# A change to a kernel

A Trainium2 kernel in raw Bass for eight cores. Each change is traced through the code before it is run; then its result is given, and at the end why.

## The inputs

From the reference program:

~~~python
D_MODEL = 1024
BATCH = 16
SEQ = 2048
DEPTH = 2
DEC_BATCH = 128
DEC_SEQ = 8
HEAD_DIM = 64
N_HEADS = D_MODEL // 128
KV_HEADS = N_HEADS // 4
Q_W = N_HEADS * HEAD_DIM
KV_W = KV_HEADS * HEAD_DIM
WINDOW = 128
CHUNK = 128
GM_GROUPS = 4
GM_W = D_MODEL // 2
GM_GW = GM_W // GM_GROUPS
SC_W = D_MODEL // 2
CONV_W = 3
D_FF = 2816
N_BRANCH = 3
IN_COLS = Q_W + 2 * KV_W + 2 * GM_W + 3 * SC_W
ALPHA = (2.0 * DEPTH) ** 0.25
BETA = (8.0 * DEPTH) ** -0.25
LN_EPS = 1e-5
def setup_inputs(seed: int = 0) -> dict:
    key = jax.random.key(seed)
    ks = iter(jax.random.split(key, 32))
    def nrm(shape, scale):
        return jax.random.normal(next(ks), shape, jnp.float32) * scale
    L, D = DEPTH, D_MODEL
    return {
        "x_prompt": nrm((BATCH, SEQ, D), 1.0),
        "x_sample": nrm((DEC_BATCH, DEC_SEQ, D), 1.0),
        "cache_k_win": nrm((L, DEC_BATCH, WINDOW, KV_HEADS, HEAD_DIM), 1.0),
        "cache_v_win": nrm((L, DEC_BATCH, WINDOW, KV_HEADS, HEAD_DIM), 1.0),
        "state_mixconv": nrm((L, DEC_BATCH, CONV_W - 1, SC_W), 1.0),
        "state_ffnconv": nrm((L, DEC_BATCH, CONV_W - 1, 2 * D_FF), 1.0),
        "w_in": nrm((L, D, IN_COLS), D ** -0.5),
        "w_gate": nrm((L, D, N_BRANCH * D), D ** -0.5),
        "b_gate": nrm((L, N_BRANCH * D), 0.1),
        "gmlp_ln_g": 1.0 + nrm((L, GM_W), 0.1),
        "gmlp_ln_b": nrm((L, GM_W), 0.1),
        "gmlp_ws": nrm((L, GM_GROUPS, CHUNK, CHUNK), CHUNK ** -0.5),
        "gmlp_bs": 1.0 + nrm((L, GM_GROUPS, CHUNK), 0.1),
        "mixconv_w": nrm((L, CONV_W, SC_W), CONV_W ** -0.5),
        "attn_sinks": nrm((L, N_HEADS), 0.5),
        "p_attn": nrm((L, Q_W, D), BETA * Q_W ** -0.5),
        "p_gmlp": nrm((L, GM_W, D), BETA * GM_W ** -0.5),
        "p_conv": nrm((L, SC_W, D), BETA * SC_W ** -0.5),
        "w_o": nrm((L, D, D), BETA * D ** -0.5),
        "ln1_g": 1.0 + nrm((L, D), 0.1),
        "ln1_b": nrm((L, D), 0.1),
        "w_up": nrm((L, D, 2 * D_FF), D ** -0.5),
        "ffn_conv_w": nrm((L, CONV_W, 2 * D_FF), CONV_W ** -0.5),
        "ffn_conv_b": nrm((L, 2 * D_FF), 0.02),
        "w_down": nrm((L, D_FF, D), BETA * D_FF ** -0.5),
        "ln2_g": 1.0 + nrm((L, D), 0.1),
        "ln2_b": nrm((L, D), 0.1),
    }
~~~

## The kernel

This version passes the check below. Parts that the changes do not touch are left out, as marked.

~~~python
import numpy as np
from contextlib import ExitStack
import concourse.bass as bass
import concourse.mybir as mybir
from concourse.bass_utils import run_bass_kernel_spmd
F32 = mybir.dt.float32
BF16 = mybir.dt.bfloat16
AF = mybir.ActivationFunctionType
ALU = mybir.AluOpType
D = 1024
DFF = 2816
NUP = 44
L = 2
# ... lines 14 to 28 left out
    def inc(self, *event):
        self.n += self.step
        assert not self.final or self.table[event] == self.n, event
        self.table[event] = self.n
        return self.sem, self.step
    def after(self, *event):
        if self.final:
            return self.sem, self.table[event]
        return self.sem, self.step
# ... lines 38 to 45 left out
    def wait_ge(self, sem, value):
        if self.seen.get(sem.name, 0) < value:
            self.e.wait_ge(sem, value)
            self.seen[sem.name] = value
class Group:
    def __init__(self, gi, kind, b, g, ngrp):
        self.gi, self.kind, self.b, self.g = gi, kind, b, g
        self.prompt = kind == 'p'
        self.nt = 8 if self.prompt else 1
        self.halves = [(0, 512), (512, 512)] if self.prompt else [(0, 128)]
        self.nh = len(self.halves)
# ... lines 57 to 59 left out
def mixer_steps(nt, prompt):
# ... lines 61 to 63 left out
    proj.append(('mc', 0))
    att = []
    if prompt:
        for t in range(nt + 2):
            if t < nt:
                att.append(('score', t))
            if 0 <= t - 1 < nt:
                att.append(('pv', t - 1))
            if 0 <= t - 2 < nt:
                att.append(('tr', t - 2))
    else:
        att.append(('sample', 0))
    out = []
    while proj or att:
        if proj:
            out.append(proj.pop(0))
# ... lines 80 to 92 stand in the diff
    if nt == 1:
        return [(j, which, 0) for j in range(hf * 11, hf * 11 + 11) for which in 'ag']
    late = [(j, which, 1) for j in range(4) for which in 'ag'] if hf == 0 else []
    out = late + [(j, which, h) for j in range(11 if hf else 4, hf * 11 + 10) for which in 'ag' for h in range(2)]
    return out + [(hf * 11 + 10, which, h) for h in range(2) for which in 'ag']
def early(i):
    return i // 2, 'ag'[i % 2], 0
# ... lines 100 to 114 stand in the diff
        self.ngrp = seqlen // 1024
        self.table, self.final = table, final
        self.bank_of = table.setdefault('bank_of', {})
        self.nc = bass.Bass("TRN2", target_bir_lowering=False, dynamic_dma_scratch_size=4096)
        self.groups = []
        for b in range(nseq):
            for g in range(self.ngrp):
                self.groups.append(Group(len(self.groups), 'p', b, g, self.ngrp))
        self.groups.append(Group(len(self.groups), 's', 0, 0, 1))
# ... lines 124 to 170 left out
    def alloc(self, es):
# ... lines 172 to 174 left out
        self.x_tok = sb("x_tok", [128, 8, D], F32)
# ... lines 176 to 184 left out
        self.lnbc = sb("lnbc", [128, 2, 1024], F32)
# ... lines 186 to 215 left out
        self.dve_done = count("dve_done")
        self.pool_done = count("pool_done")
# ... lines 218 to 225 left out
        self.xT_in = [count("xT_in%d" % t, 16) for t in range(8)]
# ... lines 227 to 239 left out
    def make_pieces(self):
        self.pieces = []
        for grp in self.groups:
            for l in range(L):
                first = len(self.pieces)
                def add(parts, pe_event):
                    nel = max(off + k * n for (off, (k, n), _) in parts)
                    self.pieces.append(dict(parts=parts, l=l, pidx=len(self.pieces) - first, nel=nel,
                                            fresh=grp.gi == 0, pe_event=pe_event))
                def win(c0, n):
                    return [(0, (8, n), self.w_in[l, :, c0:c0 + n].rearrange("(k p) c -> p k c", p=128))]
                gi = grp.gi
                add(win(C_Q, 512), ('q', gi, l, 3, grp.nh - 1))
                add(win(C_K, 256), ('v', gi, l, grp.nt - 1))
                add(win(C_GU, 512), ('gu', gi, l, 3))
                add(win(C_GV, 512), ('gv', gi, l, grp.nt - 1))
                add(win(C_SB, 512), ('sb', gi, l, 3))
                end = ('mc', gi, l) if grp.state_out else ('sh', gi, l, 3)
                add(win(C_SC, 512), end)
                add(win(C_SH, 512), end)
                for dp in range(4):
                    for i in range(3):
                        c0 = i * 1024 + dp * 256
                        add([(0, (8, 256), self.w_gate[l, :, c0:c0 + 256].rearrange("(k p) c -> p k c", p=128)),
                             (2048, (4, 256), self.p_br[i][l, :, dp * 256:(dp + 1) * 256].rearrange("(k p) c -> p k c", p=128))],
                            ('br', gi, l, dp, i, 1))
                for ch in range(2):
                    add([(0, (8, 512), self.w_o[l, :, ch * 512:(ch + 1) * 512].rearrange("(k p) c -> p k c", p=128))],
                        ('wo', gi, l, grp.nt - 1))
                for hf in range(2):
                    for (j0, nj) in UP_PIECES[hf]:
                        n = nj * 128
                        end = ('us', gi, l, j0, 'g') if grp.state_out else ('up', gi, l, j0 + nj - 1, 'g', grp.nh - 1)
                        add([(0, (8, n), self.w_up[l, :, j0 * 128:j0 * 128 + n].rearrange("(k p) c -> p k c", p=128)),
# ... lines 274 to 284 left out
    def p_fcb(self, l, col):
        return self.prm[:, l, 36 + col:36 + col + 1]
    def p_fcw(self, l, k, col):
        return self.prm[:, l, 80 + k * 44 + col:80 + k * 44 + col + 1]
# ... lines 289 to 294 stand in the diff
        i = (j % 3) * 4 + (2 if which == 'g' else 0) + h
        return self.tf[:, i, :] if i < 8 else self.macc[:, i - 8, :]
    def tensor(self, e):
        w = Waits(e)
# ... lines 299 to 302 left out
        def take(reader, *tile, banks=1):
            used[0] += used[0] % banks
            b = used[0] % 8
            used[0] += banks
            for i in range(b, b + banks):
                if freed[i] is not None:
                    w.wait_ge(*freed[i])
                freed[i] = reader
            self.bank_of[tile] = b
            return pb[:, b, :] if banks == 1 else pb[:, b:b + 2, :].rearrange("p a b -> p (a b)")
        w.wait_ge(*pool.after('identf'))
        for l in range(L):
            w.wait_ge(*self.prm_in.after(l, 4))
            st = self.tf[:, l, :]
            p = take(dve.after('prm', l), 'prm', l)
            e.transpose(p[:, 0:80], st[0:80, 0:128], self.identf[0:80, 0:80])
            e.transpose(p[:, 80:208], st[0:128, 128:256], self.identf[:])
            e.transpose(p[:, 208:212], st[0:4, 256:384], self.identf[0:4, 0:4]).then_inc(*pe.inc('prm', l))
        def gmlp_prep(grp, l):
# ... lines 322 to 326 left out
            p = take(dve.after('wst', gi, l), 'wst', gi, l)
# ... lines 328 to 331 left out
        def build_xT(grp, n, t):
            w.wait_ge(*self.xT_in[t].after(grp.gi, n))
        def half_major(grp, h, wv, c0, *ev):
            h0, cols = grp.halves[h]
            p = take(self.end_of_use(*ev, h), *ev, h)
            for kc in range(8):
                r = e.matmul(p[:, 0:cols], lhsT=wv[:, kc, c0:c0 + 128], rhs=xT[:, kc, h0:h0 + cols],
                             start=(kc == 0), stop=(kc == 7))
            r.then_inc(*pe.inc(*ev, h))
        def feature_major(grp, n, wv, c0, nk, src, event, readers):
            ps = []
            for h in range(grp.nh):
                ps.append(take(readers[h], *event, h))
            for kc in range(nk):
                for h, (h0, cols) in enumerate(grp.halves):
                    r = e.matmul(ps[h][:, 0:cols], lhsT=wv[:, kc, c0:c0 + 128], rhs=src(kc, h0, cols),
# ... lines 348 to 356 left out
        def gmlp_block(grp, l, t):
# ... lines 358 to 363 left out
            u, c0 = 12 + t // 2, (t % 2) * 512
            p = take(dve.after('sv', gi, l, t), 'gm', gi, l, t)
            for g in range(4):
                r = e.matmul(p[:, g * 128:(g + 1) * 128], lhsT=ar[:, u, c0 + g * 128:c0 + (g + 1) * 128],
                             rhs=self.wst[:, g, :], start=True, stop=True)
            r.then_inc(*pe.inc('gm', gi, l, t))
        def cache_prep(grp, l):
            gi = grp.gi
            w.wait_ge(*self.k_cache_in.after(gi, l, 3))
            for q4 in range(4):
                p = take(act.after('kcT', gi, l, q4), 'kcT', gi, l, q4)
                for j in range(4):
                    r = e.transpose(p[:, j * 128:(j + 1) * 128], self.ckst[:, q4 * 4 + j, :], self.identf[:])
                r.then_inc(*pe.inc('kcT', gi, l, q4))
        def mixer(grp, l):
            gi, nt, nh = grp.gi, grp.nt, grp.nh
# ... lines 380 to 387 stand in the diff
                if what == 'q':
                    w.wait_ge(*self.w_in_slot[n % NSLOT].after(n))
                    half_major(grp, half, wq, (i % 4) * 128, 'q', gi, l, i % 4)
                elif what == 'k':
                    w.wait_ge(*self.w_in_slot[(n + 1) % NSLOT].after(n + 1))
                    half_major(grp, half, wkv, 0, 'k', gi, l)
                else:
# ... lines 395 to 398 left out
                    p = take(end_of_use, 'v', gi, l, i)
# ... lines 400 to 402 left out
            for what, i in mixer_steps(nt, grp.prompt):
                if what == 'gu':
                    w.wait_ge(*self.w_in_slot[n_gu % NSLOT].after(n_gu))
                    feature_major(grp, n_gu, self.wview(n_gu, 0, 8, 512), i * 128, 8, from_x, ('gu', gi, l, i),
                                  [act.after('gu', gi, l, i, h) for h in range(nh)])
                elif what == 'gv':
                    w.wait_ge(*self.w_in_slot[n_gv % NSLOT].after(n_gv))
                    p = take(dve.after('gv_g', gi, l, i), 'gv', gi, l, i)
# ... lines 411 to 413 left out
                elif what == 'sb':
                    w.wait_ge(*self.w_in_slot[n_sb % NSLOT].after(n_sb))
                    feature_major(grp, n_sb, self.wview(n_sb, 0, 8, 512), i * 128, 8, from_x, ('sb', gi, l, i),
                                  [act.after('sb', gi, l, i, h) for h in range(nh)])
# ... lines 418 to 421 left out
                elif what == 'sc':
                    if i == 0 and not grp.prompt:
                        w.wait_ge(*self.smix_in.after(gi, l))
                        p = take(dve.after('u_past', gi, l), 'smix', gi, l)
# ... lines 426 to 429 left out
                    feature_major(grp, n_sc, self.wview(n_sc, 0, 8, 512), i * 128, 8, from_x, ('sc', gi, l, i),
                                  [act.after('sc', gi, l, i, h) for h in range(nh)])
                elif what == 'sh':
                    w.wait_ge(*self.w_in_slot[n_sh % NSLOT].after(n_sh))
                    feature_major(grp, n_sh, self.wview(n_sh, 0, 8, 512), i * 128, 8, from_x, ('sh', gi, l, i),
                                  [dve.after('u', gi, l, i, h) for h in range(nh)])
                elif what == 'mc' and grp.state_out:
                    pc = take(act.after('mc_c', gi, l), 'mc_c', gi, l)
                    ph = take(dve.after('mc', gi, l), 'mc_h', gi, l)
                    token_major(pc, 512, nt - 1, self.wview(n_sc, 0, 8, 512))
                    token_major(ph, 512, nt - 1, self.wview(n_sh, 0, 8, 512)).then_inc(*pe.inc('mc', gi, l))
                elif what == 'score':
                    w.wait_ge(*act.after('k', gi, l, nh - 1))
                    if not grp.first:
                        w.wait_ge(*dve.after('v_carry_in', gi, l))
                    for gI in range(2):
                        for c in ([1] if grp.first and i == 0 else [0, 1]):
                            p = take(act.after('exp', gi, l, i, gI, c), 'score', gi, l, i, gI, c)
# ... lines 448 to 451 left out
                elif what == 'pv':
                    w.wait_ge(*dve.after('v', gi, l, i))
                    w.wait_ge(*dve.after('prob', gi, l, i, 1, 1))
                    ps = [take(dve.after('attn', gi, l, i, gI), 'pv', gi, l, i, gI) for gI in range(2)]
# ... lines 456 to 463 left out
                elif what == 'tr':
                    attn_tr(grp, l, i)
                elif what == 'sample':
                    attention_sample(grp, l)
        def attn_tr(grp, l, t):
            gi = grp.gi
            w.wait_ge(*dve.after('attn', gi, l, t, 1))
            p = take(act.after('attnT', gi, l, t), 'attnT', gi, l, t)[:].bitcast(BF16)
# ... lines 472 to 474 left out
        def attention_sample(grp, l):
# ... lines 476 to 478 left out
            for gI in range(2):
                lo, hi = gI * 64, (gI + 1) * 64
                p = take(act.after('exp0', gi, l, gI), 'score0', gi, l, gI)
# ... lines 482 to 487 left out
            ps = [take(act.after('o0', gi, l, hq, 1), 'pv0', gi, l, hq) for hq in range(2)]
# ... lines 489 to 495 left out
            for gI in range(2):
                lo, hi = gI * 64, (gI + 1) * 64
                p = take(act.after('exp', gi, l, 0, gI, 1), 'score', gi, l, 0, gI, 1)
# ... lines 499 to 503 left out
            ps = [take(dve.after('attn', gi, l, 0, gI), 'pv', gi, l, 0, gI) for gI in range(2)]
# ... lines 505 to 512 left out
        def sample_ffn_prep(grp, l):
            gi = grp.gi
            for q in range(11):
                w.wait_ge(*self.sffn_in[q % 2].after(gi, l, q))
                p = take(dve.after('stT', gi, l, q), 'stT', gi, l, q)
# ... lines 518 to 520 left out
        def merge(grp, l):
            gi, nt, nh = grp.gi, grp.nt, grp.nh
            n = self.piece(gi, l, 7)
            for dp in range(4):
                for i in range(3):
# ... lines 526 to 528 left out
                    for d2 in range(2):
                        ev = (gi, l, dp, i, d2)
                        feature_major(grp, n, wg, d2 * 128, 8, from_x, ('gate',) + ev, [act.after('gate', *ev, h) for h in range(nh)])
                        if i == 0:
                            w.wait_ge(*act.after('attnT', gi, l, nt - 1))
                        elif i == 1:
                            w.wait_ge(*dve.after('gm', gi, l, nt - 1))
                        else:
                            w.wait_ge(*dve.after('conv', gi, l, 3, nh - 1))
                        feature_major(grp, n, wp, d2 * 128, 4, lambda kc, h0, cols: ar[:, i * 4 + kc, h0:h0 + cols],
                                      ('br',) + ev, [dve.after('gated', *ev, h) for h in range(nh)])
                    n += 1
        def wo(grp, l):
            gi, nt = grp.gi, grp.nt
            n = self.piece(gi, l, 19)
            w.wait_ge(*dve.after('merged', gi, l, 6, grp.nh - 1))
# ... lines 545 to 547 left out
            for t in range(nt):
                p = take(dve.after('x1', gi, l, t), 'wo', gi, l, t, banks=2)
# ... lines 550 to 552 left out
                for ch, kc in order:
                    if kc == 7:
                        w.wait_ge(*dve.after('merged', gi, l, 7, grp.nh - 1))
# ... lines 556 to 558 left out
        def ffn(grp, l):
            gi, nt, nh = grp.gi, grp.nt, grp.nh
            n = self.piece(gi, l, 21)
            def up(j, which, h):
                k, (j0, nj) = next((k, pc) for k, pc in enumerate(UP_PIECES[0] + UP_PIECES[1]) if pc[0] <= j < pc[0] + pc[1])
                w.wait_ge(*self.w_in_slot[(n + k) % NSLOT].after(n + k))
                for t in range(4 * h, min(4 * h + 4, nt)):
                    build_xT(grp, 2 * l + 1, t)
                wv = self.wview(n + k, 0 if which == 'a' else 8 * nj * 128, 8, nj * 128)
                half_major(grp, h, wv, (j - j0) * 128, 'up', gi, l, j, which)
                if grp.state_out and (j, which, h) == (j0 + nj - 1, 'g', nh - 1):
                    for part in 'ag':
                        p = take(act.after('us', gi, l, j0, part), 'us', gi, l, j0, part)
                        wv = self.wview(n + k, 0 if part == 'a' else 8 * nj * 128, 8, nj * 128)
                        token_major(p, nj * 128, nt - 1, wv).then_inc(*pe.inc('us', gi, l, j0, part))
            def down(p, hf, t, js):
                for ch in range(2):
                    for jl in js:
                        r = e.matmul(p[:, ch * 512:(ch + 1) * 512], lhsT=ar[:, 11 + jl, t * 128:(t + 1) * 128],
                                     rhs=ar[:, jl, ch * 512:(ch + 1) * 512], start=(jl == 0), stop=(jl == 10))
# ... lines 579 to 601 stand in the diff
                gmlp_prep(grp, 0)
            for l in range(L):
                if not grp.prompt:
                    cache_prep(grp, l)
                mixer(grp, l)
# ... lines 607 to 620 left out
    def scalar(self, e):
# ... lines 622 to 628 left out
            return self.pb[:, b:b + 2, :].rearrange("p a b -> p (a b)")
        for i in range(4):
            w.wait_ge(*self.const_in.after('sinks'))
            e.activation(self.E[:, i, :], tf[:, 2 * i:2 * i + 2, :].rearrange("p a b -> p (a b)"), AF.Exp).then_inc(*act.inc('E', i))
        e.activation(self.esink[:], self.esink[:], AF.Exp).then_inc(*act.inc('esink'))
# ... lines 634 to 639 stand in the diff
            gi = grp.gi
            w.wait_ge(*pool.after('ln', gi, n, t, 'out'))
            if t >= 4:
# ... lines 643 to 650 stand in the diff
                scale_x(grp, n, t)
            elif what == 'c':
                cast_x(grp, n, t)
        def evict(grp, unit, *ev):
# ... lines 655 to 657 left out
        def root(*ev):
            w.wait_ge(*dve.after(*ev, 'var'))
            st = self.lnst[:, ev[-1] % 4, :]
            e.activation(st[:, 14:15], st[:, 13:14], AF.Sqrt, bias=EPS, scale=1.0).then_inc(*act.inc(*ev, 'std'))
        def mixer(grp, l):
# ... lines 663 to 671 left out
            for what, i in qkv_order(nt, True, l == 0):
# ... lines 673 to 677 left out
                elif what == 'k':
# ... lines 679 to 685 left out
                elif what != 'v':
# ... lines 687 to 693 left out
            for what, i in mixer_steps(nt, grp.prompt):
                if what == 'gu':
                    evict(grp, 4 + i, 'gu', gi, l, i)
                elif what == 'gv':
# ... lines 698 to 701 left out
                elif what == 'sb':
                    evict(grp, 8 + i, 'sb', gi, l, i)
                elif what == 'sc':
# ... lines 705 to 709 left out
                elif what == 'mc' and grp.state_out:
# ... lines 711 to 713 left out
                elif what == 'score':
# ... lines 715 to 721 left out
                elif what == 'tr':
                    attn_tr(grp, l, i)
                elif what == 'sample':
# ... lines 725 to 744 left out
        def merge(grp, l):
# ... lines 746 to 748 left out
            for dp in range(4):
                for i in range(3):
                    for d2 in range(2):
                        ev = (gi, l, dp, i, d2)
                        w.wait_ge(*pe.after('gate', *ev))
                        for h, (h0, cols) in enumerate(grp.halves):
# ... lines 755 to 757 left out
                                         bias=self.p_bg(l, i * 8 + dp * 2 + d2), scale=1.0).then_inc(*act.inc('gate', *ev, h))
                            order.append((*ev, h))
                            k += 1
        def ffn(grp, l):
# ... lines 762 to 768 stand in the diff
                    w.wait_ge(*pool.after('edge1', gi, l, j, 'g', h))
                else:
                    w.wait_ge(*dve.after('tap0', gi, l, j, 'g', h))
                if not grp.prompt:
# ... lines 773 to 779 stand in the diff
                w.wait_ge(*pe.after('up', gi, l, j, which, h))
                p = ps('up', gi, l, j, which, h)
                if j >= 3:
                    w.wait_ge(*pool.after('h', gi, l, j - 3, h))
                elif j == 2 and nxt:
                    w.wait_ge(*pe.after('wst', nxt[0].gi, nxt[1]))
                    if not nxt[0].prompt:
                        w.wait_ge(*dve.after('gbias', nxt[0].gi, nxt[1]))
                e.activation(self.ff_slot(j, which, h)[:, 0:cols], p[:, 0:cols], AF.Identity,
                             bias=self.p_fcb(l, col), scale=w2).then_inc(*act.inc('tap2', gi, l, j, which, h))
                if grp.prompt and not (grp.last and h == 1):
                    if h == 1 and not grp.first:
                        w.wait_ge(*pool.after('edge1', gi, l, j, which, 0))
                    elif h == 0 and not grp.first:
                        w.wait_ge(*pool.after('edge1', gi - 1, l, j, which, 1))
                    edge = self.upc[:, l, col, (grp.g * 2 + h) % 2, :]
                    e.activation(edge[:, 0:2], p[:, cols - 2:cols], AF.Identity, bias=0.0, scale=w0)
# ... lines 797 to 805 stand in the diff
                        stg = self.stg0 if part == 'a' else self.stg1
                        w.wait_ge(*pe.after('us', gi, l, j0, part))
                        w.wait_ge(*self.stage_before['us' + part, gi, l, j0])
                        e.copy(stg[:, 0:nj * 128], ps('us', gi, l, j0, part)[:, 0:nj * 128]).then_inc(
                            *act.inc('us', gi, l, j0, part))
            for hf in range(2):
                if hf == 0 and nt > 1:
                    for what, i in steps(UP_ACT):
                        if what == 'i':
                            up(*early(i))
                        else:
                            norm_step(grp, 2 * l + 1, what, i)
                for item in up_rest(nt, hf):
                    up(*item)
# ... lines 820 to 835 stand in the diff
        w = Waits(e)
        pe, act, dve, pool = self.pe_done, self.act_done, self.dve_done, self.pool_done
        ar, tb, tf, macc, uT = self.ar, self.tb, self.tf, self.macc, self.uT
        def ps(*tile):
# ... lines 840 to 862 left out
        def gmlp_prep(grp, l):
# ... lines 864 to 867 left out
            e.tensor_tensor(self.wst[:], ps('wst', gi, l)[:].rearrange("p (g t) -> p g t", g=4),
                            self.maskt[:, mi, :].unsqueeze(1).to_broadcast([128, 4, 128]), ALU.mult).then_inc(*dve.inc('wst', gi, l))
        def row_stats(src, nchunk, *ev):
            st = self.lnst[:, ev[-1] % 4, :]
            for c in range(nchunk):
                r = e.bn_stats(st[:, c * 6:(c + 1) * 6], src[:, c * 512:(c + 1) * 512])
            r.then_inc(*dve.inc(*ev, 'bn'))
            w.wait_ge(*dve.after(*ev, 'bn'))
            e.bn_aggr(st[:, 12:14], st[:, 0:6 * nchunk]).then_inc(*dve.inc(*ev, 'var'))
            return st
        def inverse(*ev):
            st = self.lnst[:, ev[-1] % 4, :]
            w.wait_ge(*act.after(*ev, 'std'))
            e.reciprocal(st[:, 15:16], st[:, 14:15]).then_inc(*dve.inc(*ev, 'rstd'))
        def ln_rows(grp, n, t):
            gi = grp.gi
            x = self.x_tok[:, t, :]
            if t >= 4:
                w.wait_ge(*act.after('ln', gi, n, t - 4, 'scaled'))
            st = row_stats(x, 2, 'ln', gi, n, t)
            w.wait_ge(*self.ln_in.after(gi, n, 1))
# ... lines 889 to 894 stand in the diff
            w.wait_ge(*self.gbs_in.after(gi, l))
            sv = tf[:, 6 + t % 2, :] if grp.prompt else tf[:, 3, :]
            e.tensor_tensor(sv, ps('gm', gi, l, t)[:, 0:512], self.gbias[:].rearrange("p g t -> p (g t)"), ALU.add).then_inc(
                *dve.inc('sv', gi, l, t))
            w.wait_ge(*dve.after('sv', gi, l, t))
            w.wait_ge(*act.after('gu', gi, l, 3, min(t // 4, grp.nh - 1)))
            gu = ar[:, 4:8, t * 128:(t + 1) * 128]
            e.tensor_tensor(gu, gu, sv.rearrange("p (g t) -> p g t", g=4), ALU.mult).then_inc(*dve.inc('gm', gi, l, t))
        def conv_chunk(grp, l, c):
            gi = grp.gi
            for h, (h0, cols) in enumerate(grp.halves):
# ... lines 906 to 917 left out
                e.tensor_scalar(tmp, u2, self.p_mixw(l, 2, c), None, ALU.mult).then_inc(*dve.inc('cv2', gi, l, c, h))
                w.wait_ge(*dve.after('cv2', gi, l, c, h))
                e.scalar_tensor_tensor(tmp, u1, self.p_mixw(l, 1, c), tmp, ALU.mult, ALU.add).then_inc(*dve.inc('cv1', gi, l, c, h))
                w.wait_ge(*dve.after('cv1', gi, l, c, h))
                e.scalar_tensor_tensor(tmp, u0, self.p_mixw(l, 0, c), tmp, ALU.mult, ALU.add).then_inc(*dve.inc('cv0', gi, l, c, h))
                w.wait_ge(*dve.after('cv0', gi, l, c, h))
                w.wait_ge(*act.after('sb', gi, l, c, h))
                e.tensor_tensor(sbv, sbv, tmp, ALU.mult).then_inc(*dve.inc('conv', gi, l, c, h))
        def mixer(grp, l):
            gi, nt, nh = grp.gi, grp.nt, grp.nh
# ... lines 928 to 938 left out
            for what, i in mixer_steps(nt, grp.prompt):
                if what == 'gv':
                    w.wait_ge(*pe.after('gv', gi, l, i))
                    p = ps('gv', gi, l, i)[:, 0:512]
                    st = row_stats(p, 1, 'gv', gi, l, i)
                    inverse('gv', gi, l, i)
                    w.wait_ge(*dve.after('gv', gi, l, i, 'rstd'))
# ... lines 946 to 949 left out
                    e.scalar_tensor_tensor(tmp, p, st[:, 12:13], self.glnbc[:, 0, :], ALU.subtract, ALU.mult).then_inc(
# ... lines 951 to 953 left out
                    e.scalar_tensor_tensor(out, tmp, st[:, 15:16], self.glnbc[:, 1, :], ALU.mult, ALU.add).then_inc(
# ... lines 955 to 957 left out
                elif what == 'sb':
# ... lines 959 to 962 left out
                elif what == 'sc' and i == 0:
# ... lines 964 to 968 left out
                    elif grp.first:
# ... lines 970 to 973 left out
                elif what == 'sh':
                    w.wait_ge(*pe.after('sh', gi, l, i))
                    for h, (h0, cols) in enumerate(grp.halves):
# ... lines 977 to 984 left out
                        e.tensor_tensor(dst, src, scv, ALU.mult).then_inc(*dve.inc('u', gi, l, i, h))
                    conv_chunk(grp, l, i)
                elif what == 'mc':
# ... lines 988 to 990 left out
                    if grp.state_out:
# ... lines 992 to 995 left out
                        e.tensor_tensor(self.stg1[:, :], ps('mc_h', gi, l)[:, 0:512], tf[:, 2, :], ALU.mult).then_inc(*dve.inc('mc', gi, l))
                elif what == 'score':
# ... lines 998 to 1000 left out
                elif what == 'pv':
                    attn_norm(grp, l, i)
                elif what == 'sample':
# ... lines 1004 to 1012 left out
        def prob(t, table, gI, exp_event, event):
            w.wait_ge(*act.after(*exp_event))
            e.tensor_tensor(t, t, self.E[:, table, gI * 512:(gI + 1) * 512], ALU.mult).then_inc(*dve.inc(*event))
        def attn_norm(grp, l, t):
# ... lines 1017 to 1021 left out
            for gI in range(2):
                e.tensor_tensor(sc[:, gI * 4:(gI + 1) * 4].unsqueeze(2), pv[gI][:, :, 64:65],
                                self.esink[:, l, gI * 4:(gI + 1) * 4].unsqueeze(2), ALU.add).then_inc(*dve.inc('den', gi, l, t, gI))
# ... lines 1025 to 1027 left out
            for gI in range(2):
                e.tensor_tensor(tb[:, 8 + t % 2, gI * 256:(gI + 1) * 256].rearrange("p (h d) -> p h d", h=4), pv[gI][:, :, 0:64],
                                sc[:, 8 + gI * 4:8 + (gI + 1) * 4].unsqueeze(2).to_broadcast([128, 4, 64]), ALU.mult
                                ).then_inc(*dve.inc('attn', gi, l, t, gI))
        def merge(grp, l):
# ... lines 1033 to 1035 left out
            for dp in range(4):
                for i in range(3):
                    for d2 in range(2):
# ... lines 1039 to 1041 left out
                        for h, (h0, cols) in enumerate(grp.halves):
# ... lines 1043 to 1049 left out
                            if i == 0:
                                e.tensor_tensor(mac, p, gate, ALU.mult).then_inc(*dve.inc('gated', *ev, h))
                                continue
# ... lines 1053 to 1055 left out
                            e.tensor_tensor(tmp, p, gate, ALU.mult).then_inc(*dve.inc('gated', *ev, h))
# ... lines 1057 to 1059 left out
                            e.tensor_tensor(out, mac, tmp, ALU.add).then_inc(*dve.inc(*done))
        def wo(grp, l):
            gi, nt = grp.gi, grp.nt
            w.wait_ge(*dve.so_far())
            for t in range(nt):
# ... lines 1065 to 1070 stand in the diff
                ln_rows(grp, 2 * l + 1, t)
        def taps(grp, l, j, which, h):
            gi = grp.gi
            cols = grp.halves[h][1]
            col = j if which == 'a' else 22 + j
            w0, w1 = self.p_fcw(l, 0, col), self.p_fcw(l, 1, col)
            w.wait_ge(*pe.after('up', gi, l, j, which, h))
            ev = (gi, l, j, which, h)
            p = ps('up', *ev)[:, 0:cols]
            c0 = self.ff_slot(j, which, h)[:, 0:cols]
            w.wait_ge(*act.after('tap2', *ev))
            if grp.prompt:
                if not (grp.last and h == 1):
                    w.wait_ge(*act.after('edge', *ev))
                e.scalar_tensor_tensor(c0[:, 1:cols], p[:, 0:cols - 1], w1, c0[:, 1:cols], ALU.mult, ALU.add).then_inc(*dve.inc('tap1', *ev))
                w.wait_ge(*dve.after('tap1', *ev))
                e.scalar_tensor_tensor(c0[:, 2:cols], p[:, 0:cols - 2], w0, c0[:, 2:cols], ALU.mult, ALU.add).then_inc(*dve.inc('tap0', *ev))
            else:
                c0 = c0.rearrange("p (s j) -> p s j", j=8)
                p = p.rearrange("p (s j) -> p s j", j=8)
                cy = self.stT[:, col, :, :]
                e.scalar_tensor_tensor(c0[:, :, 1:8], p[:, :, 0:7], w1, c0[:, :, 1:8], ALU.mult, ALU.add).then_inc(*dve.inc('tap1', *ev))
                w.wait_ge(*dve.after('tap1', *ev))
                e.scalar_tensor_tensor(c0[:, :, 2:8], p[:, :, 0:6], w0, c0[:, :, 2:8], ALU.mult, ALU.add).then_inc(*dve.inc('tap0', *ev))
                w.wait_ge(*dve.after('tap0', *ev))
                e.scalar_tensor_tensor(c0[:, :, 0:1], cy[:, :, 1:2], w1, c0[:, :, 0:1], ALU.mult, ALU.add).then_inc(*dve.inc('past1', *ev))
                w.wait_ge(*dve.after('past1', *ev))
                e.scalar_tensor_tensor(c0[:, :, 0:2], cy[:, :, 0:2], w0, c0[:, :, 0:2], ALU.mult, ALU.add).then_inc(*dve.inc('past0', *ev))
        def ffn(grp, l):
            gi, nt = grp.gi, grp.nt
            for hf in range(2):
# ... lines 1102 to 1104 left out
                for t in range(nt):
                    w.wait_ge(*pe.after('dn', gi, l, hf, t))
                    x = self.x_tok[:, t, :]
                    p = ps2('dn', gi, l, hf, t)
                    if hf == 0:
                        w.wait_ge(*pool.after('ln', gi, 2 * l + 1, t, 'out'))
                        e.scalar_tensor_tensor(x, x, ALPHA, p, ALU.mult, ALU.add).then_inc(*dve.inc('x2', gi, l, hf, t))
                    else:
                        e.tensor_tensor(x, x, p, ALU.add).then_inc(*dve.inc('x2', gi, l, hf, t))
                        w.wait_ge(*dve.after('x2', gi, l, hf, t))
# ... lines 1115 to 1123 left out
        for grp in self.groups:
# ... lines 1125 to 1136 left out
    def pool(self, e):
# ... lines 1138 to 1144 left out
        def load(n):
# ... lines 1146 to 1149 left out
            if n >= NSLOT:
                w.wait_ge(*pe.after(*self.pieces[n - NSLOT]['pe_event']))
                if self.pieces[n - NSLOT]['fresh']:
                    w.wait_ge(*self.w_saved[s].after(self.pieces[n - NSLOT]['l'], self.pieces[n - NSLOT]['pidx']))
            if pc['fresh']:
# ... lines 1155 to 1163 left out
        def load_wd(grp, l, hf):
# ... lines 1165 to 1167 left out
            else:
                w.wait_ge(*pe.after('dn', gi, l, 0, grp.nt - 1))
# ... lines 1170 to 1181 left out
        def load_xb(gi, t):
# ... lines 1183 to 1185 left out
            if t >= 5:
                w.wait_ge(*self.xT_in[t - 5].after(gi, 0))
            elif gi > 0:
                for t2 in range(self.groups[gi - 1].nt):
                    w.wait_ge(*self.xT_in[t2].after(gi - 1, 2 * L - 1))
            r0 = grp.g * 1024 + t * 128
            src = self.xp[grp.b, r0:r0 + 128, :] if grp.prompt else self.xs
            e.dma_start(out=self.x_bf16(0, t), in_=src).then_inc(*self.xb_in[t % 5].inc(gi, t))
        def ln_out(grp, n, t):
# ... lines 1195 to 1201 stand in the diff
                *pool.inc('ln', gi, n, t, 'out'))
        load(0)
        for t in range(5):
            load_xb(0, t)
# ... lines 1206 to 1209 left out
        for grp in self.groups:
            gi, nh = grp.gi, grp.nh
            for l in range(L):
# ... lines 1213 to 1215 left out
                load_wd(grp, l, 0)
                for t in range(grp.nt):
                    ln_out(grp, 2 * l + 1, t)
                for i in range(19, 21):
# ... lines 1220 to 1227 stand in the diff
                        w.wait_ge(*pool.after('edge1', gi, l, j, 'g', h))
                    if not grp.prompt:
                        w.wait_ge(*dve.after('past0', gi, l, j, 'a', h))
# ... lines 1231 to 1236 stand in the diff
                        c0 = self.ff_slot(j, which, h)
                        edge = self.upc[:, l, col, 1 - (grp.g * 2 + h) % 2, :]
                        w.wait_ge(*dve.after('tap0', *ev))
                        e.tensor_tensor(c0[:, 0:2], c0[:, 0:2], edge[:, 0:2], ALU.add).then_inc(*pool.inc('edge0', *ev))
# ... lines 1241 to 1249 stand in the diff
                        product(*item)
                        if item[0] in ends and item[1:] == ('g', nh - 1):
                            load(n + NSLOT)
                            n += 1
                    while pend:
                        finish()
# ... lines 1256 to 1264 left out
    def sync(self, e):
# ... lines 1266 to 1273 left out
        for l in range(L):
            st = tf[:, l, :]
            w.wait_ge(*act.after('E', 0))
            e.dma_start(out=st[0:24, 0:128], in_=self.b_gate[l]).then_inc(*self.prm_in.inc(l, 0))
            e.dma_start(out=st[24:36, 0:128], in_=self.mixw[l]).then_inc(*self.prm_in.inc(l, 1))
            e.dma_start(out=st[36:80, 0:128], in_=self.fcb[l]).then_inc(*self.prm_in.inc(l, 2))
            e.dma_start(out=st[0:128, 128:256], in_=self.fcw[l, 0:128, :]).then_inc(*self.prm_in.inc(l, 3))
            e.dma_start(out=st[0:4, 256:384], in_=self.fcw[l, 128:132, :]).then_inc(*self.prm_in.inc(l, 4))
            w.wait_ge(*self.prm_in.after(l, 4))
        def save(n):
            if n >= len(self.pieces) or not self.pieces[n]['fresh']:
# ... lines 1285 to 1289 left out
        def save_wd(grp, l, hf):
            if grp.gi:
                return
            w.wait_ge(*self.wd_in.after(0, l, hf))
            for i, (u0, u1) in enumerate(((0, 6), (6, 11))):
                e.dma_start(out=self.scr_wd[l, hf, :, u0 * 1024:u1 * 1024],
# ... lines 1296 to 1302 stand in the diff
            e.dma_start_transpose(out=self.xT[:, :, t * 128:(t + 1) * 128], in_=self.x_bf16(n, t)).then_inc(
                *self.xT_in[t].inc(gi, n))
        def gmlp_prep(grp, l):
            gi = grp.gi
            if gi or l:
                pg, pl = (gi, l - 1) if l else (gi - 1, L - 1)
                w.wait_ge(*dve.after('merged', pg, pl, 7, self.groups[pg].nh - 1))
# ... lines 1310 to 1321 left out
        def ln_load(gi, n, g_ap, b_ap):
            if n > 1 or gi:
                pg, pn = (gi, n - 1) if n > 1 else (gi - 1, 4)
                w.wait_ge(*pool.after('ln', pg, pn, self.groups[pg].nt - 1, 'out'))
            e.dma_start(out=self.lnbc[:, 0, :], in_=g_ap.partition_broadcast(128)).then_inc(*self.ln_in.inc(gi, n, 0))
            e.dma_start(out=self.lnbc[:, 1, :], in_=b_ap.partition_broadcast(128)).then_inc(*self.ln_in.inc(gi, n, 1))
# ... lines 1328 to 1372 left out
        def ffn(grp, l):
            gi, nt = grp.gi, grp.nt
            n = self.piece(gi, l, 21)
            for hf in range(2):
# ... lines 1377 to 1395 left out
                if hf == 1 and l == L - 1:
                    nxt = self.groups[gi + 1] if gi + 1 < len(self.groups) else None
                    if nxt:
                        w.wait_ge(*pe.after('up', gi, l, 21, 'g', grp.nh - 1))
                        for t in range(min(nxt.nt, 5)):
                            transpose_x(nxt, 0, t)
                    for t in range(nt):
                        w.wait_ge(*pool.after('ln', gi, 4, t, 'out'))
                        if grp.prompt:
                            r0 = grp.g * 1024 + t * 128
                            e.dma_start(out=self.y_p[grp.b, r0:r0 + 128, :], in_=self.x_tok[:, t, :]).then_inc(*self.y_out[t].inc(gi))
                        else:
                            e.dma_start(out=self.y_s, in_=self.x_tok[:, 0, :]).then_inc(*self.y_out[0].inc(gi))
                        if nxt and (nxt.prompt or t == 0):
                            w.wait_ge(*self.y_out[t].after(gi))
                            src = self.xs
                            if nxt.prompt:
                                r0 = nxt.g * 1024 + t * 128
                                src = self.xp[nxt.b, r0:r0 + 128, :]
# ... lines 1415 to 1426 left out
        for grp in self.groups:
# ... lines 1428 to 1452 left out
    def stage_order(self):
        self.stage_before = {}
        last0 = last1 = None
        for grp in self.groups:
            if not grp.state_out:
                continue
# ... lines 1459 to 1537 left out
def run_cores(inp, ncores, nseq, seqlen):
# ... lines 1539 to 1544 left out
    for i in range(ncores):
# ... lines 1546 to 1552 left out
        in_maps.append(m)
# ... lines 1554 to 1575 left out
~~~

## The check

Each version is built for the chip and then run in the instruction-level simulator with its race detector on. The run must end, and the outputs must be finite and agree with the reference within bounds. A version can fail by a data race, a semaphore race, a deadlock, NaN or inf, wrong values, a read of memory that it has not written, or a refusal by the build. The simulator fills memory that was never written with NaN and refuses most reads of bytes that still belong to an earlier tile.

## Change 1, to the kernel above

~~~diff
--- before.py
+++ after.py
@@ -80,13 +80,12 @@
         if att:
             out.append(att.pop(0))
     return out
-WO_ACT = 'r0 s0 r1 s1 c0 r2 s2 c1 e0 r3 s3 c2 e1 r4 c3 s4 e2 r5 e3 s5'
-UP_PE = 'i0 i1 T4 i2 T5 i3 i4 T6 i5 T7 i6 i7'
-UP_ACT = 'i0 c4 r6 e4 s6 r7 c5 s7 i1 e5 i2 c6 e6 c7 i3 e7 i4 i5 i6 i7'
-DN_ACT = 'r0 s0 r1 s1 r2 s2 c0 r3 s3 e0 c1 r4 s4 e1 c2 r5 s5 e2 c3 r6 s6 e3 c4'
-QKV_PE = 'q0 q1 T5 q2 q3 T6 k0 T7 v0 v1 v2 v3'
-QKV_ACT = 'e4 q0 c5 r7 q1 s7 e5 q2 c6 q3 e6 c7 k0 e7'
-END_ACT = 'r0 s0 e0 r1 s1 e1 r2 s2 e2 r3 s3 e3 r4 s4 e4 r5 s5 e5 r6 s6 e6 e7 r7 s7'
+WO_ACT = 'r0 s0 r1 s1 c0 r2 s2 c1 r3 s3 c2 r4 c3 s4 r5 s5 c4 r6 s6'
+UP_ACT = 'i0 r7 c5 i1 c6 i2 s7 i3 i4 i5 i6 i7'
+DN_ACT = 'r0 s0 r1 s1 c0 r2 s2 c1 r3 s3 c2 r4 c3 s4 r5 s5 c4 r6 s6'
+QKV_PE = 'q0 q1 q2 q3 k0 v0 v1 v2 v3'
+QKV_ACT = 'q0 c5 r7 q1 c6 q2 s7 q3 k0'
+END_ACT = 'r0 s0 r1 s1 r2 s2 r3 s3 r4 s4 r5 s5 r6 s6 r7 s7'
 def steps(text):
     return [(x[0], int(x[1])) for x in text.split()]
 def up_rest(nt, hf):
@@ -100,15 +99,12 @@
 def qkv_order(nt, act, fresh):
     if nt == 1:
         return [('q', 0), ('q', 1), ('q', 2), ('q', 3), ('k', 0), ('v', 0)]
-    if fresh:
-        out = steps('q0 q1 q2 q3 k0 v0 v1 v2 v3')
-    else:
-        out = steps(QKV_ACT if act else QKV_PE)
+    out = steps(QKV_ACT if act and not fresh else QKV_PE)
     return out + steps('q4 q5 q6 q7 k1 v4 v5 v6 v7')
 def up_order(nt, hf):
     if nt == 1 or hf:
         return up_rest(nt, hf)
-    return [early(i) for what, i in steps(UP_PE) if what == 'i'] + up_rest(nt, hf)
+    return [early(i) for i in range(8)] + up_rest(nt, hf)
 class Prog:
     def __init__(self, nseq, seqlen, table, final):
         self.nseq, self.seqlen = nseq, seqlen
@@ -289,6 +285,8 @@
     def x_bf16(self, n, t):
         i = (t % (4 if n else 5)) * 2
         return self.tb[:, i:i + 2, :].rearrange("p a b -> p (a b)")
+    def cast_on_vector(self, grp, n, t):
+        return t == grp.nt - 1 and n < 2 * L
     def end_of_use(self, what, *ev):
         return self.dve_done.after('tap0', *ev) if what == 'up' else self.act_done.after(what, *ev)
     def ff_slot(self, j, which, h):
@@ -380,8 +378,6 @@
             n = self.piece(gi, l, 0)
             wq, wkv = self.wview(n, 0, 8, 512), self.wview(n + 1, 0, 8, 256)
             for what, i in qkv_order(nt, False, l == 0):
-                if what == 'T':
-                    continue
                 half = i if what == 'k' else i // 4
                 for t in range(4 * half, min(4 * half + 4, nt)):
                     build_xT(grp, 2 * l, t)
@@ -579,23 +575,18 @@
                 return r
             for hf in range(2):
                 if hf == 0 and nt > 1:
-                    for what, i in steps(UP_PE):
-                        if what == 'i':
-                            up(*early(i))
+                    for i in range(8):
+                        up(*early(i))
                 for item in up_rest(nt, hf):
                     up(*item)
                 w.wait_ge(*self.wd_in.after(gi, l, hf))
-                w.wait_ge(*pool.after('h', gi, l, hf * 11 + 9, nh - 1))
-                ps = [take(dve.after('x2', gi, l, hf, t), 'dn', gi, l, hf, t, banks=2) for t in range(min(nt, 2))]
-                for t in range(min(nt, 2)):
-                    down(ps[t], hf, t, range(10))
                 for t in range(nt):
+                    p = take(dve.after('x2', gi, l, hf, t), 'dn', gi, l, hf, t, banks=2)
+                    if t == 0:
+                        w.wait_ge(*pool.after('h', gi, l, hf * 11 + 8, 0))
+                        down(p, hf, t, range(9))
                     w.wait_ge(*pool.after('h', gi, l, hf * 11 + 10, min(t // 4, nh - 1)))
-                    if t < 2:
-                        r = down(ps[t], hf, t, [10])
-                    else:
-                        p = take(dve.after('x2', gi, l, hf, t), 'dn', gi, l, hf, t, banks=2)
-                        r = down(p, hf, t, range(11))
+                    r = down(p, hf, t, range(9, 11) if t == 0 else range(11))
                     r.then_inc(*pe.inc('dn', gi, l, hf, t))
         for grp in self.groups:
             if grp.gi == 0:
@@ -634,6 +625,8 @@
         def scale_x(grp, n, t):
             gi = grp.gi
             w.wait_ge(*dve.after('ln', gi, n, t, 'rstd'))
+            if self.cast_on_vector(grp, n, t):
+                w.wait_ge(*dve.after('xb', gi, n, t))
             e.activation(self.x_tok[:, t, :], self.x_tok[:, t, :], AF.Identity, bias=0.0, scale=self.lnst[:, t % 4, 15:16]).then_inc(
                 *act.inc('ln', gi, n, t, 'scaled'))
         def cast_x(grp, n, t):
@@ -643,8 +636,6 @@
                 w.wait_ge(*self.xT_in[t - 4].after(gi, n))
             e.copy(self.x_bf16(n, t), self.x_tok[:, t, :]).then_inc(*act.inc('xb', gi, n, t))
         def norm_step(grp, n, what, t):
-            if t >= grp.nt:
-                return
             if what == 'r':
                 root('ln', grp.gi, n, t)
             elif what == 's':
@@ -762,7 +753,7 @@
             gi, nt, nh = grp.gi, grp.nt, grp.nh
             pend = []
             def finish():
-                j, h = pend.pop(0)
+                j, h, _ = pend.pop(0)
                 h0, cols = grp.halves[h]
                 full = self.ff_slot(j, 'g', h)[:, 0:cols]
                 if grp.prompt and not (grp.first and h == 0):
@@ -773,7 +764,9 @@
                     w.wait_ge(*dve.after('past0', gi, l, j, 'g', h))
                 e.activation(full, full, AF.Silu).then_inc(*act.inc('silu', gi, l, j, h))
             nxt = self.after_layer(grp, l)
+            n_up = [0]
             def up(j, which, h):
+                n_up[0] += 1
                 h0, cols = grp.halves[h]
                 col = j if which == 'a' else 22 + j
                 w0, w1, w2 = (self.p_fcw(l, k, col) for k in range(3))
@@ -797,9 +790,9 @@
                     e.activation(edge[:, 2:3], p[:, cols - 1:cols], AF.Identity, bias=0.0, scale=w1).then_inc(
                         *act.inc('edge', gi, l, j, which, h))
                 if which == 'g':
-                    pend.append((j, h))
-                    while len(pend) > 2:
-                        finish()
+                    pend.append((j, h, n_up[0]))
+                while pend and pend[0][2] <= n_up[0] - 2:
+                    finish()
                 j0, nj = next(pc for pc in UP_PIECES[0] + UP_PIECES[1] if pc[0] <= j < pc[0] + pc[1])
                 if grp.state_out and (j, which, h) == (j0 + nj - 1, 'g', grp.nh - 1):
                     for part in 'ag':
@@ -820,16 +813,16 @@
                 while pend:
                     finish()
                 if hf == 1 and l < L - 1:
-                    for what, i in steps(DN_ACT if nt > 1 else 'r0 s0 c0 e0'):
+                    for what, i in steps(DN_ACT if nt > 1 else 'r0 s0'):
                         norm_step(grp, 2 * l + 2, what, i)
                 elif hf == 1:
-                    for what, i in steps(END_ACT):
+                    for what, i in steps(END_ACT if nt > 1 else 'r0 s0'):
                         norm_step(grp, 2 * L, what, i)
         for grp in self.groups:
             for l in range(L):
                 mixer(grp, l)
                 merge(grp, l)
-                for what, i in steps(WO_ACT if grp.prompt else 'r0 s0 c0 e0'):
+                for what, i in steps(WO_ACT if grp.prompt else 'r0 s0'):
                     norm_step(grp, 2 * l + 1, what, i)
                 ffn(grp, l)
     def vector(self, e):
@@ -889,6 +882,12 @@
             w.wait_ge(*dve.after('ln', gi, n, t, 'var'))
             e.scalar_tensor_tensor(x, x, st[:, 12:13], self.lnbc[:, 0, :], ALU.subtract, ALU.mult).then_inc(*dve.inc('ln', gi, n, t, 'g'))
             inverse('ln', gi, n, t)
+            if self.cast_on_vector(grp, n, t):
+                w.wait_ge(*dve.after('ln', gi, n, t, 'rstd'))
+                if t >= 4:
+                    w.wait_ge(*self.xT_in[t - 4].after(gi, n))
+                e.scalar_tensor_tensor(self.x_bf16(n, t), x, st[:, 15:16], self.lnbc[:, 1, :], ALU.mult, ALU.add).then_inc(
+                    *dve.inc('xb', gi, n, t))
         def gmlp_block(grp, l, t):
             gi = grp.gi
             w.wait_ge(*pe.after('gm', gi, l, t))
@@ -1065,6 +1064,8 @@
                 w.wait_ge(*pe.after('wo', gi, l, t))
                 if l == 0:
                     w.wait_ge(*self.x_in[t].after('x', gi))
+                else:
+                    w.wait_ge(*pool.after('ln', gi, 2 * l, t, 'out'))
                 x = self.x_tok[:, t, :]
                 e.scalar_tensor_tensor(x, x, ALPHA, ps2('wo', gi, l, t), ALU.mult, ALU.add).then_inc(*dve.inc('x1', gi, l, t))
                 w.wait_ge(*dve.after('x1', gi, l, t))
@@ -1195,7 +1196,7 @@
             gi = grp.gi
             x = self.x_tok[:, t, :]
             w.wait_ge(*act.after('ln', gi, n, t, 'scaled'))
-            if t + 1 < grp.nt and t != 3:
+            if t + 1 < grp.nt and t not in (3, 6):
                 w.wait_ge(*dve.after('ln', gi, n, t + 1, 'g'))
             w.wait_ge(*self.ln_in.after(gi, n, 1))
             e.tensor_tensor(x, x, self.lnbc[:, 1, :], ALU.add).then_inc(
@@ -1220,8 +1221,9 @@
                     load(n + i + NSLOT)
                 n += 21
                 pend = []
+                n_up = [0]
                 def finish():
-                    j, h = pend.pop(0)
+                    j, h, _ = pend.pop(0)
                     h0, cols = grp.halves[h]
                     w.wait_ge(*act.after('silu', gi, l, j, h))
                     if grp.prompt and not (grp.first and h == 0):
@@ -1231,6 +1233,9 @@
                     e.tensor_tensor(ar[:, 11 + j % 11, h0:h0 + cols], self.ff_slot(j, 'a', h)[:, 0:cols],
                                     self.ff_slot(j, 'g', h)[:, 0:cols], ALU.mult).then_inc(*pool.inc('h', gi, l, j, h))
                 def product(j, which, h):
+                    n_up[0] += 1
+                    while pend and pend[0][2] <= n_up[0] - 3:
+                        finish()
                     col = j if which == 'a' else 22 + j
                     ev = (gi, l, j, which, h)
                     if grp.prompt and not (grp.first and h == 0):
@@ -1241,9 +1246,7 @@
                         w.wait_ge(*pool.after('edge0', *ev))
                         e.tensor_tensor(c0[:, 0:1], c0[:, 0:1], edge[:, 2:3], ALU.add).then_inc(*pool.inc('edge1', *ev))
                     if which == 'g':
-                        pend.append((j, h))
-                        while len(pend) > 2:
-                            finish()
+                        pend.append((j, h, n_up[0]))
                 ends = [j0 + nj - 1 for j0, nj in UP_PIECES[0] + UP_PIECES[1]]
                 for hf in range(2):
                     for item in up_order(grp.nt, hf):
@@ -1296,7 +1299,9 @@
                             in_=self.ar[:, u0:u1, :].rearrange("p u c -> p (u c)")).then_inc(*self.wd_saved[i].inc(l, hf))
         def transpose_x(grp, n, t):
             gi = grp.gi
-            if n:
+            if self.cast_on_vector(grp, n, t) and n:
+                w.wait_ge(*dve.after('xb', gi, n, t))
+            elif n:
                 w.wait_ge(*act.after('xb', gi, n, t))
             else:
                 w.wait_ge(*self.xb_in[t % 5].after(gi, t))
~~~

### Trace

1. The hunks, in order.
 - Step strings: `e*` tokens and `T*` tokens go; `c7` goes; `r6 s6` move from the up phase into `WO_ACT`; `s7` moves within `UP_ACT` and `QKV_ACT`.
 - `qkv_order`, `up_order`: `UP_PE` and the fresh list go.
 - New `cast_on_vector`: last tile, n < 4.
 - TensorE: `T` skip removed; early loop rewritten; `dn` takes one two-bank tile at a time, 9 units early for t = 0 only.
 - ScalarE: `scale_x` waits for `dve xb`; the `t >= grp.nt` guard goes; silu lag is counted in items (2).
 - VectorE: writes `x_bf16(n, t)` in `tb` for the last tile, event `('xb', gi, n, t)`; `wo` waits for `pool ln out` when l = 1.
 - Pool: `ln_out` skips the g wait for t = 6 too; product lag is 3 items.
 - SP: `transpose_x` waits for `dve xb` on that tile.

2. Step strings. The printed `norm_step` knows only `r`, `s`, `c`, so `e*` did nothing. For n = 1 and 3: `WO_ACT` gives r0-r6, s0-s6, c0-c4; `UP_ACT` gives r7, c5, c6, s7. For n = 2: `DN_ACT` and `QKV_ACT` give the same set. Every tile is rooted and scaled once, and tiles 0-6 are cast once. For n = 4, `END_ACT` gives r0-r7, s0-s7 and nothing is cast, matching `n < 2 * L`.

3. Does the removed guard let t reach 1 on the sample group (nt = 1)? `WO_ACT` is chosen only for prompts, `UP_ACT` sits under `nt > 1`, `qkv_order` returns only q, k, v for nt = 1, and both tails now choose `'r0 s0'`. No out-of-range tile arises.

4. The new vector cast. `scalar_tensor_tensor(x_bf16, x, st[:, 15:16], lnbc[:, 1, :], mult, add)` has SBUF operands starting at partition 0, [128, 1024] each, and a [128, 1] scalar. x holds (x-mean)*g, so the result is the normalised row plus bias, the same value as scale then bias. Is the same-engine read safe? The Trainium skill says a dependent DVE pair needs a semaphore. `w.wait_ge(*dve.after('ln', gi, n, t, 'rstd'))` stands before it, and `g` increments the same counter earlier, so that value covers both x and the reciprocal. lnbc is covered by `ln_in.after(gi, n, 1)`.

5. Can ScalarE overwrite x while the cast reads it? `scale_x` waits for `dve xb` on exactly that tile, and pool's bias add waits for `scaled`. The next `ln_load` waits for the last pool `out`, hence for the cast's read of lnbc.

6. Destination slot for t = 7: (7 % 4)*2 = 6, so tb units 6 and 7, last used by t = 3. The vector code waits for `xT_in[3].after(gi, n)`; that transpose waits for `act xb` 3. Write and DMA read of tile 3 are both finished. For the sample, t = 0 uses units 0 and 1 without such a wait. Who used them last? For n = 1 and 3 the cast follows `pe.after('wo', ...)`, which follows merge and the attention reads; for n = 2 it follows `pe dn`, and TensorE waited for `xT_in[0]` of n = 1 before `up`. For n = 1 and 3 VectorE's own earlier writes are closed by `dve.so_far()` in `wo`. Uses of tb inside omitted lines cannot be checked.

7. The next reader and writer: `transpose_x` takes `dve xb` when n > 0, `xb_in` for n = 0. `load_xb` for the next group waits for every `xT_in[t2]` at n = 3, so for the vector write.

8. x_tok after the change: with the cast off ScalarE, TensorE's progress no longer implies that pool finished tile 7. At l = 1, `wo` rewrites x and now waits for `pool.after('ln', gi, 2*l, t, 'out')`, n = 2. At hf = 0 in `ffn` the printed wait on `ln 2l+1 out` covers n = 1 and 3. At l = 0 the rows come from `x_in`. For hf = 1 the hf = 0 access already passed. Closed.

9. Can r7 after i0 deadlock? VectorE stops in `inverse(7)` after x1 7, var 7 and g 7. ScalarE reaches r7 after i0, which needs TensorE `up(0,a,0)`: xT 0-3, from c0-c3 in `WO_ACT`, and a bank freed by x1 4. It holds. c5 needs pool out 5, which needs s5 and g6; c6 needs pool out 6, with s6 done and no g wait. i1 and i2 need banks freed by x1, done before `inverse(7)`. s7 needs xb 7, which needs `xT_in[3]`, already castable. Pool is held in `ln_out(7)` until s7, yet the first silu comes only at i3, after s7. For n = 2, q0 takes a bank freed by x2, so r7 follows likewise. Within `WO_ACT`, c4 needs g5, which precedes s5; c3 needs no g4 because t = 3 is skipped. The g7 wait dropped for t = 6 is not needed for Pool's add on tile 6: it still waits for `scaled` 6, which waited for `rstd` 6, behind VectorE's accesses to that tile.

10. Lag rules. Item numbers for a prompt: early j 0-3 h0 are 1-8, late j 0-3 h1 are 9-16, then j = 4 is 17-20 (a0 a1 g0 g1), up to j = 9 at 37-40, then 41-44 for j = 10. ScalarE does silu of item m at the end of item m+2; pool does h of m at the start of m+3. `up` at j >= 3 waits for h(j-3). Item 7 needs h of item 2, produced at pool item 5: holds. Item 15 needs h of 10, at 13. Item 29 needs h of 19, at 22. In the sample, a-item 2j+1 needs h of item 2j-4, at 2j-1: holds.

11. Item 20 needs 19, finishing up to 16, silu at 18. Item 44 needs 42, finishing up to 39, silu at 41. Silu m waits for pool edge1 m, whose product finishes at most m-3, silu at m-1. Both queues flush at each half's end. No cycle.

12. `dn`. Units 0-8 at t = 0 wait for h(hf*11+8, 0). Pool finishes FIFO, so h of j <= 8 in half 0 is written; t = 0 reads columns 0-127 only. Units 9 and 10 then wait for h(hf*11+10, 0), which follows h of j = 9 in both halves. Tiles 4-7 wait for half 1. `start=(jl == 0)` fires once per ch, each ch in its own bank, so units 9 and 10 accumulate on set bits. The take order, hence the bank rotation, is as before: tiles 0, 1, 2, and on.

13. Removed events: ScalarE no longer produces `xb` for the last tile. The printed waiter is `transpose_x`, which was redirected. SP's surrounding order is omitted and not judged.

14. Weighing. No printed access is left unordered, and every moved wait has its increment ahead of it. The riskiest new access is VectorE's write to tb units 6 and 7, closed by `self.xT_in[t - 4].after(gi, n)`, with x protected by the `dve xb` wait in `scale_x`. The remaining doubt is in omitted uses of tb and SP order. The forecast is a pass.

Verdict before the run: it passes the check (chance of passing: 87 in 100).

### Result

The version passed the check. It also gave the right result on a Trainium2 chip.

## Why change 1 passed

A near version failed with a data race:

~~~text
RaceCondition: Single-core race (core 0)
READ(x_tok) without proper synchronization with prior op WRITE(x_tok) which is Pool instruction #1980, but this READ is only synchronized with Pool instructions through #1979.
Prior Instruction I-49082 :  PL TensorTensor out=[dt.float32@x_tok_set:[[8192, 128], [1, 1024]]] in=[dt.float32@x_tok_set:[[8192, 128], [1, 1024]], dt.float32@lnbc_set+1024:[[2048, 128], [1, 1024]]] op=AluOpType.add  update:S[pool_done]++1
[cut]
~~~

From that version to this one:

~~~diff
--- before.py
+++ after.py
@@ -1065,4 +1065,6 @@
                 if l == 0:
                     w.wait_ge(*self.x_in[t].after('x', gi))
+                else:
+                    w.wait_ge(*pool.after('ln', gi, 2 * l, t, 'out'))
                 x = self.x_tok[:, t, :]
                 e.scalar_tensor_tensor(x, x, ALPHA, ps2('wo', gi, l, t), ALU.mult, ALU.add).then_inc(*dve.inc('x1', gi, l, t))
~~~

The easiest place to break was VectorE's read of `x_tok` in `wo` at l = 1. `cast_x` waits for `pool.after('ln', gi, n, t, 'out')`, so the ScalarE cast of the last tile used to carry Pool's bias add through `xb`, `transpose_x`, `xT_in` and TensorE to VectorE. Now `cast_on_vector` makes that copy from x before Pool's add. Its `xb` reaches `transpose_x` without Pool, so `pe.after('wo', ...)` no longer proves that x is final.

The two versions differ only in `w.wait_ge(*pool.after('ln', gi, 2 * l, t, 'out'))`. Without it the message names a READ(x_tok) against Pool's add with `lnbc_set+1024`, synchronised through #1979 when #1980 was needed. The write carries no offset in `x_tok_set`, which means tile 0. In a prompt group tile 0 is still cast by ScalarE after Pool's add. The pair is therefore likely the sample group, where tile 0 is the last tile, and the reader likely `wo`'s `scalar_tensor_tensor`; the message is cut.

The rule comes from the message and the code: a reader on another engine needs a wait, direct or through other engines' waits, that covers the writer's completion.

The trace in hindsight. The forecast was right. Step 8 decided it: "TensorE's progress no longer implies that pool finished tile 7", closed by the new wait in `wo`. It spoke of tile 7 only, while the near version's message shows tile 0; the same line covers both. The last step ranked the `tb` write as the riskiest access, although the near version failed on `x_tok`. Steps 10 and 11, recounted, hold. No step of it fails.

Steps 6 and 13 left uses of `tb` and SP's order in omitted lines open. The simulator pass settles those for the simulator, and the reported chip run gave the right result.

To carry over. When a cast moves to an engine that no longer waits for a third engine's in-place update, find each later access of that buffer which was ordered after the update only through the cast, including the single-tile group where the last tile is tile 0.
